# A change to a kernel

A Trainium2 kernel in raw Bass. Each change is traced through the code before it is run; then its result is given, and at the end why.

## The inputs

From the reference program:

~~~python
D_MODEL = 2048
BATCH = 1
SEQ = 256
DEPTH = 4
N_MIXERS = 4
N_SSD = (DEPTH + 3) // 4
N_FOX = (DEPTH + 2) // 4
N_MLA = (DEPTH + 1) // 4
N_S5 = DEPTH // 4
ALPHA = (2.0 * DEPTH) ** 0.25
BETA = (8.0 * DEPTH) ** -0.25
LN_EPS = 1e-5
RMS_EPS = 1e-6
Q_BLOCK = 128
SSD_EXPAND = 2
SSD_D_INNER = SSD_EXPAND * D_MODEL
SSD_HEADDIM = 64
SSD_HEADS = SSD_D_INNER // SSD_HEADDIM
SSD_GROUPS = 8
SSD_STATE = 128
SSD_CONV = 4
SSD_CHUNK = 128
SSD_CONV_DIM = SSD_D_INNER + 2 * SSD_GROUPS * SSD_STATE
SSD_IN_DIM = SSD_D_INNER + SSD_CONV_DIM + SSD_HEADS
DT_PROJ_SCALE = 0.1
FOX_HEADS = 16
FOX_HEAD_DIM = D_MODEL // FOX_HEADS
FOX_WIDTH = FOX_HEADS * FOX_HEAD_DIM
FOX_IN_DIM = 4 * FOX_WIDTH + FOX_HEADS
FGATE_PROJ_SCALE = 0.1
MLA_HEADS = 16
MLA_Q_RANK = 512
MLA_KV_RANK = 512
MLA_NOPE = 128
MLA_ROPE = 64
MLA_V = 128
MLA_WIDTH = MLA_HEADS * MLA_V
MLA_IN_DIM = MLA_Q_RANK + MLA_KV_RANK + MLA_ROPE + MLA_WIDTH
ROPE_BASE = 10000.0
S5_WIDTH = D_MODEL
S5_GROUP = 16
def setup_inputs(seed=0):
    out = dict(first_inputs(seed))
    for name, value in second_inputs(seed + 1).items():
        if name != "x":
            out[name + "_2"] = value
    return out
def setup_inputs(seed=0):
    import zlib
    import numpy as np
    out = dict(_drawn_inputs(seed))
    spreads = {}
    factors = {'ssd_conv_b': 5.59,
     'ssd_norm_w': 8.0,
     'mla_q_norm': 8.0,
     'mla_kv_norm': 8.0,
     's5_lambda_re': 64.0,
     's5_lambda_im': 64.0,
     's5_log_step': 64.0,
     's5_b_re': 64.0,
     's5_b_im': 64.0,
     's5_c_re': 64.0,
     's5_c_im': 64.0,
     's5_d': 6.666,
     's5_w_glu': 2.892,
     's5_b_glu': 8.0,
     'g_mix_2': 3.149,
     'diff_lambda_2': 4.531,
     'diff_subln_2': 5.566,
     'g_cross_2': 8.0,
     'g_mem_2': 8.0,
     'g_ffn_2': 4.094,
     'conv_b_2': 28.654,
     'g_final_2': 7.703}
    for name, (base, spread) in spreads.items():
        noise = np.random.default_rng([zlib.crc32(name.encode()), seed]).standard_normal(out[name].shape)
        drawn = base * np.exp(spread * noise) if base else spread * noise
        out[name] = jnp.asarray(drawn.astype(out[name].dtype))
    for name, factor in factors.items():
        out[name] = (out[name] * factor).astype(out[name].dtype)
    return out
~~~

## The kernel

This version passes the check below. Parts that the changes do not touch are left out, as marked.

~~~python
from contextlib import ExitStack
import numpy as np
import concourse.bass as bass
from concourse import mybir
F32 = mybir.dt.float32
F32R = mybir.dt.float32r
I32 = mybir.dt.int32
ACT = mybir.ActivationFunctionType
ALU = mybir.AluOpType
AX = mybir.AxisListType
P = 128
T = 256
TT = T // P
D = 2048
KC = D // P
N = 512
SLOT = 4 * N
RAWS = 2
PARTS = 4
LEAD = 3
# ... lines 21 to 24 left out
SSD_GROUPS, SSD_HEADS, SSD_INNER = 8, 64, 4096
# ... lines 26 to 29 left out
FOX_SLOT = SSD_GROUPS * 16 + 1
MLA_SLOT = FOX_SLOT + 4 * 20 + 1
S5_SLOT = MLA_SLOT + 9 + 4 * 12
CKV_SLOT = S5_SLOT + 64
MIX_SLOT = CKV_SLOT + 8
CROSS_SLOT = MIX_SLOT + 8 * 12
FFN_SLOT = CROSS_SLOT + 8
# ... lines 37 to 39 left out
    at = [0]
# ... lines 41 to 214 left out
class At:
    def __init__(self, first, step=0, it=None):
        self.first, self.step, self.it = first, step, it
    def plus(self, k):
        return At(self.first + k, self.step, self.it)
    def half(self):
        assert self.step % 2 == 0
        return At(self.first // 2, self.step // 2, self.it)
    def times(self, k):
        return At(self.first * k, self.step * k, self.it)
    def value(self):
        return self.first if self.it is None else self.it * self.step + self.first
def wait(engine, sem, at, k=0):
    at = at.plus(k) if isinstance(at, At) else At(at + k)
    if at.it is not None:
        assert at.step + at.first > 0
        engine.wait_ge(sem, at.value())
    elif at.first > 0:
        engine.wait_ge(sem, at.first)
class Claims:
# ... lines 235 to 242 left out
    def claim(self, pair):
        if self.it is None:
            self.used[pair] += 1
            return At(self.used[pair] - 1)
        self.local[pair] += 1
        return At(self.used[pair] - self.start * self.step[pair] + self.local[pair] - 1, self.step[pair], self.it)
# ... lines 249 to 251 left out
def program(nc, a, keep):
# ... lines 253 to 256 left out
    acc = sb("acc", [P, TT, D])
    XH = sb("XH", [P, KC, T], F32R)
    XL = sb("XL", [P, KC, T], F32R)
    raw = sb("raw", [P, RAWS, SLOT])
    WH = sb("WH", [P, PARTS, SLOT], F32R)
    WL = sb("WL", [P, PARTS, SLOT], F32R)
# ... lines 263 to 405 left out
    bank = [banks[:, i, :] for i in range(8)]
# ... lines 407 to 411 left out
    raw_loaded = [sem(f"raw_loaded{i}") for i in range(RAWS)]
    hi_ready = sem("hi_ready")
    lo_ready = sem("lo_ready")
    slots_used = sem("slots_used")
    free = [sem("pair0_free"), sem("pair1_free")]
# ... lines 417 to 419 left out
    src_ready = sem("src_ready")
# ... lines 421 to 423 left out
    half_done = sem("half_done")
# ... lines 425 to 484 left out
    headl_ready = sem("headl_ready")
# ... lines 486 to 551 left out
    def slot_width(n):
        r = n.first + n.step - MIX_SLOT
        if not 0 <= r < CROSS_SLOT - MIX_SLOT:
            return SLOT
        return 4 * 384 if r < 8 or (r - 8) % 12 < 8 else 2 * N
    EARLY = {x + LEAD for x in (FOX_SLOT, MLA_SLOT, S5_SLOT, MIX_SLOT, CROSS_SLOT, FFN_SLOT)}
    def split_high(act, n, early=False):
        if n.it is None and (n.first >= SLOTS or (n.first in EARLY and not early)):
            return
        wait(act, raw_loaded[n.first % RAWS], n.half().times(16), 16)
        wait(act, slots_used, n, 1 - PARTS)
        at = slice(0, slot_width(n))
        nc.scalar.activation(WH[:, n.first % PARTS, at], raw[:, n.first % RAWS, at], ACT.Copy).then_inc(hi_ready, 1)
    def split_low(dve, n, early=False):
        if n.it is None and (n.first >= SLOTS or (n.first in EARLY and not early)):
            return
        wait(dve, hi_ready, n, 1)
# ... lines 569 to 574 stand in the diff
        place = n.first % PARTS
        wh = WH[:, place, 0:chunks * width].rearrange("p (k n) -> p k n", k=chunks)
        wl = WL[:, place, 0:chunks * width].rearrange("p (k n) -> p k n", k=chunks)
        lo, hi = cols or (0, width)
        for k in only or range(chunks):
            for tt in tts:
                out = pairs[pair][tt][:, lo:hi]
                at = slice(tt * P, tt * P + P)
                start, stop = first and k == 0, last and k == chunks - 1
# ... lines 584 to 586 left out
        if done:
            ins.then_inc(slots_used, 1)
    def products_across(pe, n, pair, s, ks=range(4)):
        wait(pe, lo_ready, n, 1)
        place = n.first % PARTS
        wh = WH[:, place, :].rearrange("p (k n) -> p k n", k=4)
        wl = WL[:, place, :].rearrange("p (k n) -> p k n", k=4)
        for k in ks:
            for c in range(4):
                out = banks[:, 2 * pair + c // 2, (c % 2) * T:(c % 2) * T + T]
                at = slice(c * P, c * P + P)
                start, stop = s == 0 and k == 0 and c % 2 == 0, s == 3 and k == 3 and c % 2 == 1
                nc.tensor.matmul(out, wh[:, k, at], XH[:, 4 * s + k, :], start=start, stop=False)
                nc.tensor.matmul(out, wl[:, k, at], XH[:, 4 * s + k, :], start=False, stop=False)
                ins = nc.tensor.matmul(out, wh[:, k, at], XL[:, 4 * s + k, :], start=False, stop=stop)
        if ks[-1] == 3:
            ins.then_inc(slots_used, 1)
# ... lines 604 to 626 stand in the diff
        return ins
    def first_products(pe, claims, n, width, pair, i, source):
        wait(pe, free[pair], claims.claim(pair))
        for s in range(3):
            pe.wait_ge(xl_ready, 8 * i + s + 1)
            products(pe, n.plus(s), 4, width, pair, s == 0, False, k0=4 * s, tts=(0,), done=False)
        turn_groups(pe, i, source, 4, 6)
        for s in range(3):
            pe.wait_ge(xl_ready, 8 * i + 4 + s + 1)
            products(pe, n.plus(s), 4, width, pair, s == 0, False, k0=4 * s, tts=(1,))
            if s < 2:
                turn_groups(pe, i, source, 6 + s, 7 + s)
        pe.wait_ge(xl_ready, 8 * i + 8)
        products(pe, n.plus(3), 4, width, pair, False, True, k0=12)
    def add_half(dve, slot, tt, c):
        if tt == 0:
            half_count[0] += 1
            dve.wait_ge(half_done, half_count[0])
        else:
            dve.wait_ge(slots_used, slot + c + 1)
        at = acc[:, tt, c * N:c * N + N]
        ins = nc.vector.tensor_tensor(at, at, bank[c][:, :], ALU.add)
        if c % 2:
            ins.then_inc(free[c // 2], 1)
# ... lines 651 to 653 left out
    def add_out(dve, n, c, pair):
        wait(dve, slots_used, n, c + 1)
        for tt in range(TT):
            at = acc[:, tt, c * N:c * N + N]
            ins = nc.vector.tensor_tensor(at, at, pairs[pair][tt][:, :], ALU.add)
        ins.then_inc(free[pair], 1)
    def evacuate(act, dst, pair, n, width=N):
        wait(act, slots_used, n, 1)
        for tt in range(TT):
            ins = nc.scalar.activation(dst[:, tt, 0:width], pairs[pair][tt][:, 0:width], ACT.Copy)
        ins.then_inc(free[pair], 1)
# ... lines 665 to 669 left out
    def narrow_products(pe, n, out):
        wait(pe, lo_ready, n, 1)
        place = n.first % PARTS
        wh = WH[:, place, :].rearrange("p (k n) -> p k n", k=KC)
        wl = WL[:, place, :].rearrange("p (k n) -> p k n", k=KC)
# ... lines 675 to 678 left out
        ins.then_inc(slots_used, 1)
    def turn_groups(pe, i, source, lo, hi):
        for q in range(lo, hi):
# ... lines 682 to 685 left out
            else:
                pe.wait_ge(src_ready, 4 * turn_after[i] + 2 * tt + c // 8 + 1)
            wait(pe, xl_ready, 8 * i + q - 3)
            for k in range(4):
                ins = nc.tensor.transpose(bank[4 + q % 4][:, k * P:k * P + P],
                                          source[:, tt, (c + k) * P:(c + k + 1) * P], ident)
            ins.then_inc(xt_done, 1)
    def turn_high(act, i, lo=0, hi=8):
        for q in range(lo, hi):
            tt, c = q // 4, 4 * (q % 4)
            if i == 5:
                act.wait_ge(slots_used, CKV_SLOT + 2 * (q % 4) + 2)
# ... lines 698 to 700 left out
    def turn_low(dve, i, lo=0, hi=8):
        for q in range(lo, hi):
            tt, c = q // 4, 4 * (q % 4)
            dve.wait_ge(xh_ready, 8 * i + q + 1)
            at = (slice(None), slice(c, c + 4), slice(tt * P, tt * P + P))
            nc.vector.tensor_tensor(XL[at], bank[4 + q % 4][:, :].rearrange("p (k t) -> p k t", k=4),
                                    XH[at].bitcast(F32), ALU.subtract).then_inc(xl_ready, 1)
    def scale_residual(dve):
        for tt in range(TT):
            nc.vector.tensor_scalar(acc[:, tt, :], acc[:, tt, :], ALPHA, None, ALU.mult)
        dve.drain()
    turn_after = {0: 0, 1: 0, 2: 1, 3: 2, 4: 3, 5: 5, 6: 6, 7: 7}
    HALVES = [(tt, slice(h * D // 2, (h + 1) * D // 2)) for tt in range(TT) for h in range(2)]
    def statistics(dve, source, c):
# ... lines 715 to 743 stand in the diff
        split_high(act, At(slot + 2 + LEAD))
        if i is not None:
            turn_high(act, i, 2, 4)
        split_high(act, At(slot + 3 + LEAD))
        if i is not None:
            split_high(act, At(slot + 4 + LEAD), True)
            turn_high(act, i, 4, 8)
    def aggregate(dve, tt, of=stats):
# ... lines 752 to 754 left out
    def layer_norm(r):
        def norm(dve, tt):
# ... lines 757 to 760 left out
            for at in halves:
                nc.vector.scalar_tensor_tensor(acc[:, tt, at], acc[:, tt, at], mv[:, tt, 0:1], gain[:, at],
                                               ALU.subtract, ALU.mult)
            dve.drain()
            dve.wait_ge(pow_done, ask("pow"))
            for at in halves:
                nc.vector.scalar_tensor_tensor(acc[:, tt, at], acc[:, tt, at], powout[:, tt:tt + 1], offs[:, at],
                                               ALU.mult, ALU.add).then_inc(src_ready, 1)
        return norm
    def rms_norm(r, source, target):
        def norm(dve, tt, of=stats):
            aggregate(dve, tt, of)
            one = slice(tt, tt + 1)
# ... lines 774 to 779 left out
            for t, at in HALVES:
                if t == tt:
                    nc.vector.scalar_tensor_tensor(target[:, tt, at], source[:, tt, at], powout[:, one], gain[:, at],
                                                   ALU.mult, ALU.mult).then_inc(src_ready, 1)
        return norm
    def power(pool, count, lo=0, hi=TT):
# ... lines 786 to 795 stand in the diff
    for r in range(1, 10):
        loads += 32 if r in LAYER_NORMS else 16
        norm_count[r] = loads
    def load_norm(pool, r):
        if r > 1:
            pool.wait_ge(src_ready, 4 * (r - 1))
# ... lines 802 to 804 left out
    def ssd_tensor(pe, claims):
# ... lines 806 to 828 left out
        def group(g, n, first):
            if first:
                first_products(pe, claims, n, 256, 0, 0, acc)
            else:
                wait(pe, free[0], claims.claim(0))
# ... lines 834 to 840 left out
            wait(pe, free[1], claims.claim(1))
# ... lines 842 to 846 left out
            wait(pe, free[0], claims.claim(0))
# ... lines 848 to 852 left out
            for k in range(6):
                for tt in range(TT):
                    source = natx[:, tt, k * P:k * P + P] if k < 4 else natbc[:, tt, (k - 4) * P:(k - 3) * P]
                    ins = nc.tensor.transpose(bank[4 + k // 2][:, (k % 2) * T + tt * P:(k % 2) * T + tt * P + P],
                                              source, ident)
# ... lines 858 to 891 left out
        last_products(pe, claims, FOX_SLOT - 4, 1, acc)
    def ssd_scalar(act):
# ... lines 894 to 964 left out
        wait(act, slots_used, FOX_SLOT - 4)
        high_out(At(SSD_GROUPS - 1))
        last_splits(act, FOX_SLOT - 4, 1)
    def nwg(g, k):
        if g.it is None:
            return nw[:, 4 * g.first + k:4 * g.first + k + 1]
        return nw[:, bass.ds(g.it * 4 + (4 * g.first + k), 1)]
    def ssd_vector(dve):
        dve.wait_ge(params_loaded, 16 * 5)
        nc.vector.tensor_scalar(hrow[:, :], hrow[:, :], 0.5, None, ALU.mult)
        def time_steps(n):
            wait(dve, slots_used, n, 1)
# ... lines 977 to 983 left out
            nc.vector.scalar_tensor_tensor(acsT, acsT, -1.0, t2, ALU.add, ALU.subtract)
# ... lines 985 to 987 left out
            nc.vector.tensor_tensor(t3, t3, acsT, ALU.subtract)
# ... lines 989 to 1004 left out
        def heads(x, g, lo=0, n=E8):
            if g.it is None:
# ... lines 1007 to 1012 left out
        def low_out(g):
            wait(dve, yh_ready, g, 1)
            for k in range(4):
                ins = nc.vector.scalar_tensor_tensor(
                    YL[:, k, :], bank[6 + k // 2][:, (k % 2) * T:(k % 2) * T + T], nwg(g, k),
                    YH[:, k, :].bitcast(F32), ALU.mult, ALU.subtract)
            ins.then_inc(yl_ready, 1)
        def seg(g, k):
# ... lines 1021 to 1024 left out
            for e in range(4):
                h = 4 * half + e
                ins = nc.vector.tensor_scalar(decay[:, k % 2, e, :], arow[:, h, c * P:c * P + P],
                                              acsg[:, c, h:h + 1], 0.0, ALU.subtract, ALU.min)
# ... lines 1029 to 1034 left out
        def group(g, n, first):
# ... lines 1036 to 1045 left out
            if g.it is None:
                xs = slice(4 * g.first, 4 * g.first + 4)
                bc = slice(32 + g.first, 48, 8)
# ... lines 1049 to 1144 left out
        last_out(dve, FOX_SLOT - 4, 1, layer_norm(1))
    def load_decay_rows(pool, g):
        if g.it is None:
# ... lines 1148 to 1163 left out
    MLA_HEAD, MIX_HEAD, CROSS_HEAD = 16, 32, 48
# ... lines 1165 to 1169 left out
    def pick(at):
        return slice(at.first, at.first + 1) if at.it is None else bass.ds(at.value(), 1)
# ... lines 1172 to 1177 left out
        for j, at in enumerate((0, K_AT[kind])):
# ... lines 1179 to 1185 left out
    def scores(pe, m, kind):
# ... lines 1187 to 1190 left out
        for c in range(2 if kind == "diff" else 1):
            rows = slice(64 * c, 64 * c + 64) if kind == "diff" else slice(0, P)
            for q, lo, keys in ((0, 0, P), (1, P, T)):
                at = slice(q * P, q * P + P)
                out = bank[5 + c][:, lo:lo + keys]
                ins = nc.tensor.matmul(out, qk[rows, 0, at], qk[rows, 1, 0:keys], start=True, stop=kind != "mla")
# ... lines 1197 to 1199 left out
    def turn_probs(pe, m, kind):
        if kind == "diff":
            wait(pe, mixed_ready, m, 1 - MIX_HEAD)
# ... lines 1203 to 1208 left out
    def values(pe, m, p, kind):
        wait(pe, probT_ready, m, 1)
        wait(pe, headl_ready, m)
# ... lines 1212 to 1217 left out
        for tt in range(TT):
            ins = nc.tensor.transpose(bank[7][:, T + tt * P:T + tt * P + P], yh[:, tt, :], ident)
        ins.then_inc(headT_done, 1)
    def head_to_sbuf(act, m, p, pair, n, kind):
        wait(act, slots_used, n, 1)
        wait(act, head_ready, m, -1)
        for tt in range(TT):
            ins = nc.scalar.activation(nat[:, p, tt, 0:WIDTH[kind]], pairs[pair][tt][:, 0:WIDTH[kind]], ACT.Copy)
        ins.then_inc(free[pair], 1)
# ... lines 1227 to 1250 left out
    def logits(dve, m, kind):
        if kind == "fox":
            dve.drain()
            for q, lo, keys in ((0, 0, P), (1, P, T)):
                nc.vector.scalar_tensor_tensor(
                    bias[:, lo:lo + keys], mask[:, lo:lo + keys], cumq[:, q, pick(m)],
                    cumk[:, pick(m), 0:keys].rearrange("p h t -> p (h t)"), ALU.add, ALU.subtract)
# ... lines 1258 to 1261 left out
        else:
            added = toep[:, pick(m.plus(-MIX_HEAD)), :].rearrange("p h t -> p (h t)")
            if kind == "diff" and m.it is None:
# ... lines 1265 to 1278 left out
    def mix_maps(dve, m):
# ... lines 1280 to 1287 left out
        for q, lo, keys in ((0, 0, P), (1, P, T)):
            ins = nc.vector.scalar_tensor_tensor(prob[:, lo:lo + keys], prob[:, lo:lo + keys], rsum[:, 0, q:q + 1],
                                                 prob2[:, lo:lo + keys], ALU.mult, ALU.subtract)
# ... lines 1291 to 1298 left out
    def head_output(dve, m, p, kind, place):
# ... lines 1300 to 1304 left out
        for tt in range(TT):
# ... lines 1306 to 1322 left out
        wait(dve, pow_done, m, 1 - MIX_HEAD + POWERS_BEFORE_MIX)
        for tt in range(TT):
            ins = nc.vector.tensor_scalar(yh[:, tt, :], yh[:, tt, :], powout[:, tt:tt + 1], None, ALU.mult)
        ins.then_inc(head_ready, 1)
    def head_low(dve, m, place, kind):
        wait(dve, headh_ready, m, 1)
        nc.vector.scalar_tensor_tensor(YL[:, place, :], bank[7][:, T:2 * T],
                                       subg[:, 0:1] if kind == "diff" else HEAD_SCALE[kind],
                                       YH[:, place, :].bitcast(F32), ALU.mult, ALU.subtract).then_inc(headl_ready, 1)
    def fox_tensor(pe, claims):
# ... lines 1333 to 1341 left out
        def body(m, n, first):
            o = 0
            for h in range(4):
                pair, p = h % 2, h % 2
                before, two = not (first and h == 0), not (first and h < 2)
                if first and h == 0:
                    first_products(pe, claims, n, N, pair, 1, acc)
                else:
                    wait(pe, free[pair], claims.claim(pair))
# ... lines 1351 to 1368 left out
                if h == 1 and not first:
                    o = 4
                    wait(pe, headl_ready, m)
                    for c in range(4):
                        out_products_of(pe, claims, n.plus(8), c, c % 2)
        body(At(0), At(FOX_SLOT), True)
        with pe.Fori(1, 4) as it:
            claims.loop(it, (4, 4))
# ... lines 1377 to 1397 stand in the diff
        if kind == "mla":
            dve.wait_ge(head_nat, m + 1)
# ... lines 1400 to 1409 stand in the diff
            act.wait_ge(act_asked, served_act[0])
            nc.scalar.activation(f2[:, :], f2[:, :], ACT.Exp, scale=-1.0)
            act.drain()
            nc.scalar.activation(f3[:, :], f2[:, :], ACT.Ln, bias=1.0).then_inc(act_done, 1)
        def body(m, n, first):
# ... lines 1415 to 1433 left out
        body(At(0), At(FOX_SLOT), True)
        with act.Fori(1, 4) as it:
            body(At(0, 4, it), At(FOX_SLOT - 3, 20, it), False)
        last_heads_scalar(act, FOX_HEADS - 1, "fox", MLA_SLOT - 4, 2)
    def fox_vector(dve):
        def forget_gates(n):
            dve.wait_ge(params_loaded, 16 * 6)
            wait(dve, slots_used, n, 1)
# ... lines 1442 to 1448 left out
            nc.vector.scalar_tensor_tensor(lf[:, :], lf[:, :], -1.0, f2[:, :], ALU.add, ALU.subtract)
# ... lines 1450 to 1452 left out
            nc.vector.tensor_tensor(f3[:, :], f3[:, :], lf[:, :], ALU.subtract)
            dve.drain()
            nc.vector.scalar_tensor_tensor(lf[:, :], f1[:, :], 0.0, f3[:, :], ALU.min, ALU.subtract)
# ... lines 1456 to 1497 left out
        body(At(0), At(FOX_SLOT), True)
        with dve.Fori(1, 4) as it:
            body(At(0, 4, it), At(FOX_SLOT - 3, 20, it), False)
        last_heads_vector(dve, FOX_HEADS - 1, "fox", MLA_SLOT - 4, 2, layer_norm(2))
# ... lines 1502 to 1504 left out
    def mla_tensor(pe, claims):
        first_products(pe, claims, At(MLA_SLOT), N, 0, 2, acc)
        wait(pe, free[1], claims.claim(1))
        for s in range(4):
            products(pe, At(MLA_SLOT + 4 + s), 4, N, 1, s == 0, s == 3, k0=4 * s)
        narrow_products(pe, At(MLA_SLOT + 8), bank[5][:, 0:T])
        pe.wait_ge(kpe_rows, 1)
        for tt in range(TT):
# ... lines 1513 to 1523 left out
        for tt in range(TT):
# ... lines 1525 to 1527 left out
        def up(n, m, pair):
            wait(pe, free[pair], claims.claim(pair))
            products(pe, n, 4, 448, pair, True, True, LH, LL, cols=(0, 192), done=False)
            products(pe, n, 4, 448, pair, True, True, LH, LL, k0=4, cols=(192, 448))
        def body(m, n, first):
# ... lines 1533 to 1538 left out
            wait(pe, free[1], claims.claim(1))
# ... lines 1540 to 1563 left out
            if not first:
                wait(pe, headl_ready, m)
# ... lines 1566 to 1578 left out
            turn_head(pe, m)
            up(o.plus(1), m, 1)
            values(pe, m.plus(1), 1, "mla")
            turn_qk(pe, m.plus(2), 0, "mla")
        body(At(MLA_HEAD), At(MLA_SLOT + 9), True)
        with pe.Fori(1, 4) as it:
# ... lines 1585 to 1596 stand in the diff
        nc.scalar.activation(cossin[:, 1, :, :], ang[:, :, :], ACT.Sin)
        nc.scalar.activation(cossin[:, 0, :, :], ang[:, :, :], ACT.Sin, scale=0.5).then_inc(act_done, 1)
        act.wait_ge(par_loaded, 16)
        nc.scalar.activation(tmp5[:, TMP, :], par5[:, LSTEP, :], ACT.Exp).then_inc(step_ready, 1)
        for j in range(2):
            for s in range(4):
                split_high(act, At(MLA_SLOT + 4 * j + s + LEAD))
            evacuate(act, lat[:, j, :, :], j, At(MLA_SLOT + 4 * j + 3))
        split_high(act, At(MLA_SLOT + 8 + LEAD))
# ... lines 1606 to 1648 left out
        body(At(MLA_HEAD), At(MLA_SLOT + 9), At(0), True)
# ... lines 1650 to 1653 left out
        with act.Fori(1, 4) as it:
            body(At(MLA_HEAD, 4, it), At(MLA_SLOT + 5, 12, it), At(0, 1, it), False)
        head_high(act, At(MIX_HEAD - 3), 1, "mla")
        exponentials(act, At(MIX_HEAD - 2), "mla")
        last_heads_scalar(act, MIX_HEAD - 1, "mla", S5_SLOT - 4, 3)
    def rotate(source, lo, target):
        x1, x2 = source[:, :, lo:lo + 32], source[:, :, lo + 32:lo + 64]
# ... lines 1661 to 1666 left out
        nc.vector.tensor_tensor(target[:, :, 0:32], target[:, :, 0:32], rt[:, :, 0:32], ALU.subtract)
        return nc.vector.tensor_tensor(target[:, :, 32:64], target[:, :, 32:64], rt[:, :, 32:64], ALU.add)
    def mla_vector(dve):
# ... lines 1670 to 1672 left out
        for tt in range(TT):
# ... lines 1674 to 1680 left out
        for s in range(8):
            split_low(dve, At(MLA_SLOT + s + LEAD))
# ... lines 1683 to 1689 left out
        dve.wait_ge(slots_used, MLA_SLOT + 9)
        nc.vector.tensor_copy(kpeT[:, :], bank[5][0:64, 0:T]).then_inc(kpe_rows, 1)
        split_low(dve, At(MLA_SLOT + 8 + LEAD))
# ... lines 1693 to 1708 left out
        for j in range(2):
            for tt in range(TT):
                dve.wait_ge(lath_ready, 2 * j + tt + 1)
                at = (slice(None), slice(4 * j, 4 * j + 4), slice(tt * P, tt * P + P))
                nc.vector.tensor_tensor(LL[at], bank[4 + 2 * j + tt][:, :].rearrange("p (k t) -> p k t", k=4),
                                        LH[at].bitcast(F32), ALU.subtract).then_inc(latl_ready, 1)
# ... lines 1715 to 1773 left out
        body(At(MLA_HEAD), At(MLA_SLOT + 9), At(0), True)
        with dve.Fori(1, 4) as it:
            body(At(MLA_HEAD, 4, it), At(MLA_SLOT + 5, 12, it), At(0, 1, it), False)
        m = At(MIX_HEAD - 2)
# ... lines 1778 to 1781 left out
        last_heads_vector(dve, MIX_HEAD - 1, "mla", S5_SLOT - 4, 3, layer_norm(3))
    def whole_turns(dve, x, k):
        nc.vector.tensor_scalar(k, x, 1 / TWO_PI, MAGIC, ALU.mult, ALU.add)
        dve.drain()
        nc.vector.tensor_scalar(k, k, MAGIC, None, ALU.subtract)
# ... lines 1787 to 1797 left out
    def s5_tensor(pe, claims):
        def across(i, ks=range(4)):
            pair, s = BLOCK5[i]
            if s == 0 and ks[0] == 0:
                wait(pe, free[pair], claims.claim(pair))
            if i >= 32 and ks[0] == 0:
                pe.wait_ge(y5l_ready, s + 1)
            products_across(pe, At(S5_SLOT + i), pair, s, ks)
# ... lines 1806 to 1844 left out
        turn_groups(pe, 3, acc, 4, 6)
        for i in range(4):
            pe.wait_ge(xl_ready, 28 + i + 1)
            across(i)
            if i < 2:
                turn_groups(pe, 3, acc, 6 + i, 7 + i)
# ... lines 1851 to 1867 left out
        def outs(j, i, swap=0):
            pe.wait_ge(o5l_ready, j + 1)
            for c in range(4):
                out_products_of(pe, claims, At(S5_SLOT + i), c, (c + swap) % 2)
        def gate(j, i, pair):
            wait(pe, free[pair], claims.claim(pair))
            for s in range(4):
                products_across(pe, At(S5_SLOT + i + s), pair, s)
# ... lines 1876 to 1886 left out
    def s5_scalar(act):
# ... lines 1888 to 1930 left out
        def keep_z(b):
            act.wait_ge(slots_used, n + 16 + 4 * b + 4)
            pair = b % 2
            nc.scalar.activation(z5[:, 4 * b:4 * b + 4, :].rearrange("p c t -> p (c t)"),
                                 banks[:, 2 * pair:2 * pair + 2, :].rearrange("p b n -> p (b n)"),
                                 ACT.Copy).then_inc(free[pair], 1)
# ... lines 1937 to 1939 left out
        act.wait_ge(slots_used, n + 4)
# ... lines 1941 to 1944 left out
        stack(0, (1, 4), range(16)).then_inc(free[0], 1)
        for c in range(CHUNKS5):
            if c == 14:
                act.wait_ge(slots_used, n + 32)
# ... lines 1949 to 1955 left out
            if 2 <= c < 8:
                if c % 2 == 0:
                    act.wait_ge(slots_used, n + 4 * b + 4)
                    stack(b, (0, 4), range(8))
                else:
                    stack(b, (0, 4), range(8, 16)).then_inc(free[b % 2], 1)
# ... lines 1962 to 1983 left out
        def glu(j, pair, last):
            nc.scalar.activation(tz5[:, :, :], z5[:, 4 * j:4 * j + 4, :], ACT.Tanh, scale=0.5).then_inc(ztanh_ready, 1)
            act.wait_ge(slots_used, n + last + 1)
# ... lines 1987 to 1989 left out
            ins.then_inc(free[pair], 1)
            act.drain().then_inc(gtanh5_ready, 1)
        def high_gated(j, last):
            act.wait_ge(o5_ready, j + 1)
            if last:
                act.wait_ge(slots_used, n + last)
# ... lines 1996 to 2018 left out
    def s5_vector(dve):
# ... lines 2020 to 2090 left out
        def lows(q):
            dve.wait_ge(y5h_ready, q + 1)
            at = (slice(None), slice(4 * q, 4 * q + 4), slice(None))
            nc.vector.tensor_tensor(XL[at], uy5[at], XH[at].bitcast(F32), ALU.subtract).then_inc(y5l_ready, 1)
# ... lines 2095 to 2132 left out
        def low_gated(j):
            dve.wait_ge(o5h_ready, j + 1)
            nc.vector.tensor_tensor(YL[:, :, :], q5[:, :, :], YH[:, :, :].bitcast(F32), ALU.subtract).then_inc(o5l_ready, 1)
# ... lines 2136 to 2154 left out
        slot = CKV_SLOT - 4
# ... lines 2156 to 2162 left out
        for tt in range(TT):
# ... lines 2164 to 2236 left out
    def s5_pool(pool):
        pool.wait_ge(src_ready, 12)
# ... lines 2239 to 2263 left out
    def memory_tensor(pe, claims):
        for j in range(2):
            wait(pe, free[j], claims.claim(j))
# ... lines 2267 to 2273 left out
        wait(pe, free[1], claims.claim(1))
# ... lines 2275 to 2282 left out
    def memory_scalar(act):
# ... lines 2284 to 2296 left out
        ins.then_inc(free[1], 1)
# ... lines 2298 to 2313 left out
        for tt in range(TT):
# ... lines 2315 to 2343 left out
    def mix_tensor(pe, claims):
        def body(m, n, kind, before, first):
            for h in range(2):
# ... lines 2347 to 2349 left out
                wait(pe, free[h], claims.claim(h))
# ... lines 2351 to 2366 left out
            if not first:
                wait(pe, headl_ready, m)
# ... lines 2369 to 2380 left out
    def mix_scalar(act):
# ... lines 2382 to 2395 left out
        with act.Fori(1, 3) as it:
            body(At(MIX_HEAD, 2, it), At(MIX_SLOT - 4, 12, it), "diff", "diff", False)
        body(At(MIX_HEAD + 6), At(MIX_SLOT + 32), "flat", "diff", False)
        with act.Fori(4, 8) as it:
            body(At(MIX_HEAD, 2, it), At(MIX_SLOT - 4, 12, it), "flat", "flat", False)
        last_heads_scalar(act, CROSS_HEAD - 1, "flat", CROSS_SLOT - 4, 6, 2)
    def mix_vector(dve):
# ... lines 2403 to 2423 left out
        body(At(MIX_HEAD), At(MIX_SLOT), "diff", "diff", True)
        with dve.Fori(1, 3) as it:
            body(At(MIX_HEAD, 2, it), At(MIX_SLOT - 4, 12, it), "diff", "diff", False)
        body(At(MIX_HEAD + 6), At(MIX_SLOT + 32), "flat", "diff", False)
        with dve.Fori(4, 8) as it:
            body(At(MIX_HEAD, 2, it), At(MIX_SLOT - 4, 12, it), "flat", "flat", False)
        asked["pow"] += 6
        last_heads_vector(dve, CROSS_HEAD - 1, "flat", CROSS_SLOT - 4, 6, rms_norm(7, acc, src), 2)
# ... lines 2432 to 2437 left out
    def cross_tensor(pe, claims):
        first_products(pe, claims, At(CROSS_SLOT), N, 0, 6, src)
# ... lines 2440 to 2460 left out
        wait(pe, free[1], claims.claim(1))
# ... lines 2462 to 2476 left out
        last_products(pe, claims, CROSS_SLOT + 4, 7, src)
    def cross_scalar(act):
        for s in range(4):
            split_high(act, At(CROSS_SLOT + s + LEAD))
        evacuate(act, nat[:, 0, :, :], 0, At(CROSS_SLOT + 3))
# ... lines 2482 to 2493 left out
        last_splits(act, CROSS_SLOT + 4, 7)
    def cross_vector(dve):
        for s in range(4):
            split_low(dve, At(CROSS_SLOT + s + LEAD))
# ... lines 2498 to 2514 left out
        for tt in range(TT):
# ... lines 2516 to 2518 left out
        ins.then_inc(free[1], 1)
        dve.drain().then_inc(co_nat, 1)
        dve.wait_ge(coh_ready, 1)
        for b in range(2):
            nc.vector.tensor_tensor(YL[:, 2 * b:2 * b + 2, :].rearrange("p h t -> p (h t)"), bank[4 + b][:, :],
                                    YH[:, 2 * b:2 * b + 2, :].bitcast(F32).rearrange("p h t -> p (h t)"), ALU.subtract)
        dve.drain().then_inc(col_ready, 1)
        last_out(dve, CROSS_SLOT + 4, 7, rms_norm(8, acc, src))
    FF_BLOCKS = DFF // N
    def ffn_tensor(pe, claims):
        def turn_block(source, b):
            for k in range(4):
                for tt in range(TT):
                    ins = nc.tensor.transpose(bank[b + k // 2][:, (k % 2) * T + tt * P:(k % 2) * T + tt * P + P],
                                              source[:, tt, k * P:k * P + P], ident)
# ... lines 2534 to 2537 left out
        def body(i, n, first):
            if first:
                first_products(pe, claims, n, N, 0, 7, src)
            else:
                wait(pe, free[0], claims.claim(0))
# ... lines 2543 to 2551 left out
            else:
                wait(pe, free[1], claims.claim(1))
# ... lines 2554 to 2557 left out
            if not first:
                for c in range(1, 4):
                    out_products_of(pe, claims, n.plus(4), c, 1 - c % 2)
                wait(pe, free[1], claims.claim(1))
# ... lines 2562 to 2564 left out
        body(At(0), At(FFN_SLOT), True)
        with pe.Fori(1, FF_BLOCKS) as it:
            claims.loop(it, (3, 3))
            body(At(0, 1, it), At(FFN_SLOT - 4, 12, it), False)
# ... lines 2569 to 2571 left out
        last_products(pe, claims, SLOTS - 4, None, None)
    def ffn_scalar(act):
# ... lines 2574 to 2596 left out
        body(At(0), At(FFN_SLOT), True)
        with act.Fori(1, FF_BLOCKS) as it:
            body(At(0, 1, it), At(FFN_SLOT - 4, 12, it), False)
        high(At(FF_BLOCKS - 1))
        last_splits(act, SLOTS - 4, None)
    def ffn_vector(dve):
# ... lines 2603 to 2610 left out
        def low(i):
            wait(dve, fh_ready, i, 1)
            nc.vector.tensor_tensor(YL[:, :, :], hh[:, :, :], YH[:, :, :].bitcast(F32), ALU.subtract).then_inc(fl_ready, 1)
        def body(i, n, first):
            dve.drain()
            at = i.times(4)
            at = slice(0, 4) if at.it is None else bass.ds(at.value(), 4)
# ... lines 2618 to 2651 left out
        body(At(0), At(FFN_SLOT), True)
        with dve.Fori(1, FF_BLOCKS) as it:
            body(At(0, 1, it), At(FFN_SLOT - 4, 12, it), False)
        hidden(At(FF_BLOCKS - 1))
        low(At(FF_BLOCKS - 1))
        last_out(dve, SLOTS - 4, None, rms_norm(9, acc, src))
    block = keep.enter_context(nc.Block())
    @block.sync
    def _(sp):
        for tt in range(TT):
            sp.dma_start(acc[:, tt, :], a["x"][tt * P:tt * P + P, :]).then_inc(x_loaded[tt], 16)
        for s in range(RAWS):
            sp.dma_start(raw[:, s, :], a["stream"][s]).then_inc(raw_loaded[s], 16)
        with sp.Fori(1, SLOTS // RAWS) as it:
            for s in range(RAWS):
                sp.wait_ge(lo_ready, it * RAWS + (s + 1 - RAWS))
                sp.dma_start(raw[:, s, :], a["stream"][bass.ds(it * RAWS + s, 1), :, :].rearrange("s p n -> (s p) n")).then_inc(raw_loaded[s], 16)
        sp.wait_ge(lo_ready, SLOTS - RAWS)
        sp.dma_start(raw[:, (SLOTS - 1) % RAWS, :], a["stream"][SLOTS - 1]).then_inc(raw_loaded[(SLOTS - 1) % RAWS], 16)
        for tt in range(TT):
            sp.wait_ge(src_ready, 32 + 2 * tt + 2)
# ... lines 2673 to 2675 left out
    def _(pool):
        pool.dma_start(con[:, :], a["con"]).then_inc(params_loaded, 16)
        pool.dma_start(hrow[:, :], a["ssd_rows"].rearrange("o h -> (o h)").partition_broadcast(P)).then_inc(params_loaded, 16)
        pool.dma_start(hcol[:, :], a["ssd_cols"]).then_inc(params_loaded, 16)
        pool.dma_start(cw[:, :, :], a["ssd_taps"]).then_inc(params_loaded, 16)
        pool.dma_start(nw[:, :], a["ssd_norm"]).then_inc(params_loaded, 16)
        load_norm(pool, 1)
# ... lines 2683 to 2689 stand in the diff
        pool.wait_ge(cum_stored, 16)
# ... lines 2691 to 2697 stand in the diff
        pool.dma_start(par5, a["s5_par"]).then_inc(par_loaded, 16)
        served_pool[0] += 1
        power(pool, served_pool[0], 0, 4)
        s5_powers(pool)
        pool.wait_ge(headl_ready, MIX_HEAD)
        pool.dma_start(d5[:, :], a["s5_d"]).then_inc(s5_loaded, 16)
        pool.dma_start(bg5[:, :], a["s5_bglu"]).then_inc(s5_loaded, 16)
        nc.gpsimd.memset(bs5[:, :, :, :, :].rearrange("p x j s i -> p (x j s i)"), 0.0)
# ... lines 2706 to 2721 stand in the diff
    @block.scalar
    def _(act):
        turn_high(act, 0, 0, 4)
        for n in range(LEAD):
            split_high(act, At(n))
# ... lines 2727 to 2762 left out
    def _(pe):
        claims = Claims()
        turn_groups(pe, 0, acc, 0, 4)
# ... lines 2766 to 2785 left out
~~~

## The check

Each version is built for the chip and then run in the instruction-level simulator with its race detector on. The run must end, and the outputs must be finite and agree with the reference within bounds. A version can fail by a data race, a semaphore race, a deadlock, NaN or inf, wrong values, a read of memory that it has not written, or a refusal by the build. The simulator fills memory that was never written with NaN and refuses most reads of bytes that still belong to an earlier tile.

## Change 1, to the kernel above

~~~diff
--- before.py
+++ after.py
@@ -569,6 +569,14 @@
         at = slice(0, slot_width(n))
         nc.vector.tensor_tensor(WL[:, n.first % PARTS, at], raw[:, n.first % RAWS, at],
                                 WH[:, n.first % PARTS, at].bitcast(F32), ALU.subtract).then_inc(lo_ready, 1)
+    def first_lows(pool, slot, r):
+        pool.wait_ge(src_ready, 4 * (r - 1) + 2)
+        for n in range(slot, slot + 2):
+            pool.wait_ge(hi_ready, n + 1)
+            pool.wait_ge(lo_ready, n)
+            at = slice(0, slot_width(At(n)))
+            nc.gpsimd.tensor_tensor(WL[:, n % PARTS, at], raw[:, n % RAWS, at], WH[:, n % PARTS, at].bitcast(F32),
+                                    ALU.subtract).then_inc(lo_ready, 1)
     def products(pe, n, chunks, width, pair, first, last, xh=XH, xl=XL, k0=0, cols=None, done=True, only=None,
                  tts=range(TT)):
         wait(pe, lo_ready, n, 1)
@@ -604,23 +612,29 @@
     def out_products_of(pe, claims, n, c, pair, chunks=4, first=0):
         wait(pe, free[pair], claims.claim(pair))
         products(pe, n.plus(c), chunks, N, pair, True, True, YH, YL, k0=first)
-    def last_products(pe, claims, slot, i, source, chunks=4):
+    def begin_half(pe, claims, slot, chunks, begun, c, upto):
+        if begun[c] == 0 and c % 2 == 0:
+            wait(pe, free[c // 2], claims.claim(c // 2))
+        half_products(pe, At(slot + c), chunks, bank[c][:, :], 0, range(begun[c], upto))
+        begun[c] = upto
+    def last_products(pe, claims, slot, i, source, chunks=4, begun=(0, 0, 0, 0)):
         for tt in range(TT):
             for c in range(4):
-                if c % 2 == 0:
+                if c % 2 == 0 and (tt or not begun[c]):
                     wait(pe, free[c // 2], claims.claim(c // 2))
-                half_products(pe, At(slot + c), chunks, bank[c][:, :], tt).then_inc(slots_used if tt else half_done, 1)
+                rest = range(0 if tt else begun[c], chunks)
+                half_products(pe, At(slot + c), chunks, bank[c][:, :], tt, rest).then_inc(slots_used if tt else half_done, 1)
                 if tt == 1 and c == 2 and i is not None:
                     turn_groups(pe, i, source, 0, 2)
         if i is not None:
             turn_groups(pe, i, source, 2, 4)
-    def half_products(pe, n, chunks, out, tt):
+    def half_products(pe, n, chunks, out, tt, ks):
         wait(pe, lo_ready, n, 1)
         place = n.first % PARTS
         wh = WH[:, place, 0:chunks * N].rearrange("p (k n) -> p k n", k=chunks)
         wl = WL[:, place, 0:chunks * N].rearrange("p (k n) -> p k n", k=chunks)
         at = slice(tt * P, tt * P + P)
-        for k in range(chunks):
+        for k in ks:
             nc.tensor.matmul(out, YH[:, k, at], wh[:, k, :], start=k == 0, stop=False)
             nc.tensor.matmul(out, YH[:, k, at], wl[:, k, :], start=False, stop=False)
             ins = nc.tensor.matmul(out, YL[:, k, at], wh[:, k, :], start=False, stop=k == chunks - 1)
@@ -715,29 +729,30 @@
         dve.drain()
         for tt in range(TT):
             nc.vector.bn_stats(stats[:, tt, c, :], source[:, tt, c * N:c * N + N])
-    def last_out(dve, slot, i, norm):
-        split_low(dve, At(slot + LEAD))
+    def last_out(dve, slot, i, norm, begun=False):
+        if not begun:
+            split_low(dve, At(slot + LEAD))
         for c in range(4):
             add_half(dve, slot, 0, c)
         norm(dve, 0)
         add_half(dve, slot, 1, 0)
-        split_low(dve, At(slot + 1 + LEAD))
         if i is not None:
             turn_low(dve, i, 0, 2)
         add_half(dve, slot, 1, 1)
-        split_low(dve, At(slot + 2 + LEAD))
         if i is not None:
             turn_low(dve, i, 2, 4)
-        split_low(dve, At(slot + 3 + LEAD))
         add_half(dve, slot, 1, 2)
         add_half(dve, slot, 1, 3)
         norm(dve, 1)
         if i is not None:
+            dve.wait_ge(lo_ready, slot + 3 + LEAD)
+            split_low(dve, At(slot + 3 + LEAD))
             turn_low(dve, i, 4, 6)
             split_low(dve, At(slot + 4 + LEAD), True)
             turn_low(dve, i, 6, 8)
-    def last_splits(act, slot, i):
-        split_high(act, At(slot + LEAD))
+    def last_splits(act, slot, i, begun=False):
+        if not begun:
+            split_high(act, At(slot + LEAD))
         split_high(act, At(slot + 1 + LEAD))
         if i is not None:
             turn_high(act, i, 0, 2)
@@ -786,10 +801,12 @@
         wait(pool, pow_asked, count)
         nc.gpsimd.tensor_tensor(powout[:, lo:hi], powin[:, lo:hi], con[:, C_NHALF:C_NHALF + hi - lo],
                                 ALU.pow).then_inc(pow_done, 1)
-    def norm_powers(pool):
+    def norm_powers(pool, slot=None, r=None):
         for tt in range(TT):
             served_pool[0] += 1
             power(pool, served_pool[0], tt, tt + 1)
+            if tt == 0 and slot is not None:
+                first_lows(pool, slot, r)
     LAYER_NORMS = (1, 2, 3, 5)
     norm_count = {}
     loads = 0
@@ -1377,21 +1394,33 @@
             body(At(0, 4, it), At(FOX_SLOT - 3, 20, it), False)
             claims.end(3)
         last_heads_tensor(pe, claims, FOX_HEADS - 1, "fox", MLA_SLOT - 4, 2, acc)
-    def last_heads_tensor(pe, claims, m, kind, slot, i, source, chunks=4):
+    def last_heads_tensor(pe, claims, m, kind, slot, i, source, chunks=4, begun=None):
+        begun = begun or [0, 0, 0, 0]
+        def begin(c, upto):
+            begin_half(pe, claims, slot, chunks, begun, c, upto)
         turn_head(pe, At(m - 1))
         turn_qk(pe, At(m), m % 2, kind)
+        if chunks == 4:
+            pe.wait_ge(headl_ready, m - 1)
+            begin(0, 2)
         scores(pe, At(m), kind)
+        pe.wait_ge(headl_ready, m)
+        begin(0, chunks - 1)
+        begin(1, chunks - 1)
         turn_probs(pe, At(m), kind)
+        begin(2, chunks - 1)
         values(pe, At(m), m % 2, kind)
+        begin(3, chunks - 1)
         turn_head(pe, At(m))
         pe.wait_ge(headl_ready, m + 1)
-        last_products(pe, claims, slot, i, source, chunks)
+        last_products(pe, claims, slot, i, source, chunks, begun)
     def last_heads_scalar(act, m, kind, slot, i, places=4):
         place = m % places
         head_high(act, At(m - 1), (m - 1) % places, kind)
+        split_high(act, At(slot + LEAD))
         exponentials(act, At(m), kind)
         head_high(act, At(m), place, kind)
-        last_splits(act, slot, i)
+        last_splits(act, slot, i, True)
     def last_heads_vector(dve, m, kind, slot, i, norm, places=4):
         place = m % places
         head_low(dve, At(m - 1), (m - 1) % places, kind)
@@ -1400,10 +1429,11 @@
             rotate(nat[:, m % 2, :, :], 128, qpe).then_inc(rope_ready, 1)
         qk_to_sbuf(dve, At(m), kind)
         logits(dve, At(m), kind)
+        split_low(dve, At(slot + LEAD))
         probs_to_sbuf(dve, At(m), kind)
         head_output(dve, At(m), m % 2, kind, place)
         head_low(dve, At(m), place, kind)
-        last_out(dve, slot, i, norm)
+        last_out(dve, slot, i, norm, True)
     def fox_scalar(act):
         def forget_gates():
             served_act[0] += 1
@@ -1585,12 +1615,16 @@
             claims.loop(it, (5, 4))
             body(At(MLA_HEAD, 4, it), At(MLA_SLOT + 5, 12, it), False)
             claims.end(3)
-        m = At(MIX_HEAD - 2)
+        m, begun = At(MIX_HEAD - 2), [0, 0, 0, 0]
         scores(pe, m, "mla")
         turn_head(pe, m.plus(-1))
+        wait(pe, headl_ready, m, -1)
+        begin_half(pe, claims, S5_SLOT - 4, 4, begun, 0, 1)
+        begin_half(pe, claims, S5_SLOT - 4, 4, begun, 1, 1)
         turn_probs(pe, m, "mla")
+        begin_half(pe, claims, S5_SLOT - 4, 4, begun, 2, 1)
         values(pe, m, 0, "mla")
-        last_heads_tensor(pe, claims, MIX_HEAD - 1, "mla", S5_SLOT - 4, 3, acc)
+        last_heads_tensor(pe, claims, MIX_HEAD - 1, "mla", S5_SLOT - 4, 3, acc, 4, begun)
     def mla_scalar(act):
         served_act[0] += 1
         act.wait_ge(act_asked, served_act[0])
@@ -2683,7 +2717,7 @@
         pool.wait_ge(params_loaded, 80)
         ssd_pool(pool)
         pool.dma_start(fcol[:, :], a["fox_bias"]).then_inc(params_loaded, 16)
-        norm_powers(pool)
+        norm_powers(pool, FOX_SLOT, 1)
         load_norm(pool, 2)
         pool.wait_ge(gate_rows, 1)
         pool.dma_start(cum_dram, cumT[:, :]).then_inc(cum_stored, 16)
@@ -2691,7 +2725,7 @@
         pool.wait_ge(cum_done, 1)
         pool.dma_start(cumk[:, 2:FOX_HEADS, :].rearrange("p h t -> p (h t)"),
                        cum_dram[2:FOX_HEADS, :].rearrange("h t -> (h t)").partition_broadcast(P)).then_inc(cumk_loaded, 16)
-        norm_powers(pool)
+        norm_powers(pool, MLA_SLOT, 2)
         load_norm(pool, 3)
         pool.dma_start(angi[:, :], a["positions"]).then_inc(params_loaded, 16)
         pool.dma_start(latw[:, :], a["lat_w"].rearrange("o h -> (o h)").partition_broadcast(P)).then_inc(params_loaded, 16)
@@ -2706,16 +2740,16 @@
         nc.gpsimd.memset(cs5[:, :, :, :, :].rearrange("p x j n i -> p (x j n i)"), 0.0)
         nc.gpsimd.memset(halfpi[:, :], np.pi / 2)
         pool.drain().then_inc(zeroed, 1)
-        norm_powers(pool)
+        norm_powers(pool, S5_SLOT, 3)
         s5_pool(pool)
         pool.wait_ge(bs_ready, 16)
         pool.wait_ge(csel_ready, 16)
         load_norm(pool, 4)
         memory_pool(pool)
         mix_pool(pool)
-        norm_powers(pool)
+        norm_powers(pool, CROSS_SLOT, 7)
         load_norm(pool, 8)
-        norm_powers(pool)
+        norm_powers(pool, FFN_SLOT, 8)
         load_norm(pool, 9)
         pool.dma_start(fw[:, :, :], a["ff_taps"]).then_inc(fw_loaded, 16)
         norm_powers(pool)
~~~

### Trace

1. Hunks in order.
 - `first_lows` (new, Pool): reads `raw`, `WH`, writes `WL` for two slots, increments `lo_ready`.
 - `begin_half` (new, PE), `last_products`, `half_products(..., ks)`: banks 0-3, `free`, `half_done`, `slots_used`.
 - `last_out`, `last_splits`: two `split_low` calls dropped, one moved after `norm(dve, 1)`, the first made conditional on `begun`.
 - `norm_powers(pool, slot, r)`: calls `first_lows` after the tt=0 power.
 - `last_heads_tensor/scalar/vector`: early partial products, earlier high and low of slot+3.
 - `mla_tensor` tail: chunk 0 of columns 0, 1, 2 begun one head earlier.
 - Pool block: slots FOX/1, MLA/2, S5/3, CROSS/7, FFN/8; the final call stays bare.

2. Which lows moved? With slot = FOX_SLOT-4 and LEAD 3, the old `last_out` split slot+3..slot+6, which is FOX-1..FOX+2, then FOX+3 early. Pool now does `range(slot, slot + 2)` from FOX, so FOX and FOX+1. DVE keeps FOX-1, FOX+2 and FOX+3. None is lost or doubled. The FFN end has n >= SLOTS, where `split_low` returned at once, and its `norm_powers(pool)` has no slot. The caller with CROSS_SLOT+4 reaches FFN_SLOT, matching `norm_powers(pool, FFN_SLOT, 8)`. Widths are `SLOT` outside the MIX range, and all five starts lie outside it.

3. Can two incrementers of `lo_ready` confuse a wait? Pool does `pool.wait_ge(lo_ready, n)` with n=FOX: lows 0..FOX-1 are finished. It increments to FOX+1, waits for FOX+1, and increments to FOX+2. DVE's next increment is behind `dve.wait_ge(lo_ready, slot + 3 + LEAD)` = FOX+2. DVE's previous one is FOX-1, which Pool waited for. The sequence is totally ordered, so each value has one meaning.

4. Are Pool's memory accesses ordered? `hi_ready >= n+1` comes from ACT, which first waited `raw_loaded` and `slots_used` n+1-PARTS. So the PE reads of `WL[:, n % PARTS]` for n-4 are finished. SP refills raw for slot m after `lo_ready` m-1; for m=FOX+2 that is FOX+1, Pool's first increment. PE waits `lo_ready` n+1, and ACT overwrites WH only after `slots_used`. All accesses are chained. Pool touches SBUF only, and the `powout` accesses around it are at other addresses, so the unsynchronised cores the Trainium skill describes under GPSIMD have nothing to collide on. Subtract over 2048 fp32 elements is an ordinary elementwise operation there. The Trainium skill does not say whether a Pool write in F32R form is treated differently from DVE's; `raw` and the bitcast `WH` are the same operands DVE used.

5. Does `src_ready` 4*(r-1)+2 arrive? `norm(dve, 0)` increments twice after `pow_done` for tt=0, which Pool served just before calling `first_lows`. For r=1 the target is 2, for r=3 it is 10, for r=7 it is 26, for r=8 it is 30. `turn_after` {3:2, 6:6, 7:7} gives the same bases 8, 24, 28.

6. Can Pool's block on the second power deadlock? Power tt=1 waits for `hi_ready` FOX+2.
 - ACT: `split_high(FOX)` needs `slots_used` slot+1; `turn_high(0,2)` needs PE's transposes; `split_high(FOX+1)` needs `slots_used` slot+2.
 - PE: tt=1 needs `free[0]` and `free[1]`, given by `add_half` tt=0 before `norm(dve, 0)`; column 3 needs low slot+3, which is already split. The transposes after c==2 need `src_ready` of tt=0.
 - DVE before `norm(dve, 1)`: turn_low 0..3 needs ACT's `turn_high(2,4)`, behind `split_high(FOX+1)`, whose raw load needs `lo_ready` FOX.
 None waits on Pool's second power. The chain ends.

7. After `norm(dve, 1)`: low FOX+2 needs hi FOX+2, with raw loaded at `lo_ready` FOX+1 (Pool) and `slots_used` slot+3. ACT then does early FOX+3: load at `lo_ready` FOX+2 (Pool), `slots_used` slot+4. `turn_high(4,8)` needs PE's `turn_groups(4,6)`, after first products s=0..2, which need low FOX+2, issued by DVE ahead of `turn_low(4,6)`. DVE's early low FOX+3 needs only ACT's earlier split. The order closes, with no cycle.

8. Early high and low of slot+3 (`last_heads_scalar`, `last_heads_vector`). ACT waits `slots_used` slot and raw slot+3, loaded at `lo_ready` slot+2. Lows run consecutively and slot+3 is the next one, so slot..slot+2 precede. ACT is then past `head_high(m-1)`, which follows PE's `turn_head(m-1)`, itself after the body's products. Neither PE nor DVE needs `exponentials(m)` to get there. DVE's low stands after `logits`, and ACT's high stands before `exponentials`. The non-head callers keep `begun=False` and split inside `last_out`/`last_splits`.

9. Which chunks do the begun products read? Head h lies at place h % 4, low-ready when `headl_ready` is h+1. For fox m=15: wait 14 covers heads ..13, so places 0 and 1: `begin(0, 2)` reads k 0,1. Wait 15 covers head 14: upto 3 reads k 2. For mla: `wait(pe, headl_ready, m, -1)` at m=30 gives 29, head 28, place 0: upto 1. For chunks=2, m=47, places 2: wait 47 gives head 46 at place 0, upto 1. Nothing is read early. ACT's `head_high(m)` writes the remaining place only.

10. Can these new `headl_ready` waits hang? `values(m-1)` already waits `headl_ready` m-1. The wait for m stands after `scores(m)` and before `turn_probs`; `head_low(m-1)` is DVE's first line in `last_heads_vector`, fed by `head_high(m-1)` and `turn_head(m-1)`, both earlier. In mla, PE's `values(m.plus(1))` of the last body already waited for 29.

11. Claims and banks. c=0 claims pair 0, c=2 pair 1, once, guarded by `begun[c] == 0`; `last_products` skips when `begun[c]` is nonzero at tt=0 and claims again at tt=1. The total matches the old one. Column 1 follows column 0 and column 3 follows column 2 in every sequence. The last evacuations sit in the scalar and vector bodies; the fox, mla and mix scalar tails show no `head_to_sbuf` after them, so `free[1]` is reachable before `values`. The bank bodies of `turn_probs` and `values` are left out; visible head work uses banks 5, 6, 7 and pairs use 0-3.

12. PSUM groups: start only at k == 0, each column in its own bank, so the clear (whole 2 KiB bank, as the Trainium skill states under PSUM) hits no other open group. Transposes and scores between go to other banks. Stop comes at k == chunks-1 in `last_products`, with `range(begun[c], chunks)` = {3} or {1}, never empty; mla goes 1, 2, 3 for column 0 and 1, 3 for 1 and 2. `ins` is always bound.

13. Low of column 3: `begin(3, ...)` waits `lo_ready` slot+4. DVE's `split_low(slot+3)` precedes `probs_to_sbuf`, which `values(m)` already needed, so PE is not blocked.

14. Nothing fails in the printed lines. The riskiest new access is Pool's write of `WL` with a shared `lo_ready`; it is closed by `pool.wait_ge(lo_ready, n)` and `dve.wait_ge(lo_ready, slot + 3 + LEAD)`. The residue is the F32R write on Pool and the left-out bank lines. The forecast is a pass.

Verdict before the run: it passes the check (chance of passing: 87 in 100).

### Result

The version passed the check. It also gave the right result on a Trainium2 chip.

## Why change 1 passed

A near version deadlocked:

~~~text
DeadlockException: Deadlock detected!
simulate(): machine quiescent with 35 timeline(s) still parked — deadlock:
  core 0 I-139: parked on SemWait { wait: SyncWait { sync_type: semaphore, id: 132, ant_name: Some("gate_rows"), wait_mode: sem_ge_imm, wait_value: Some(1), wait_reg: None }, receive_overhead_ns: 8 }
  core 0 I-17066: parked on SemWait { wait: SyncWait { sync_type: semaphore, id: 103, ant_name: Some("lo_ready"), wait_mode: sem_ge_reg, wait_value: None, wait_reg: Some("SP_tmp_61") }, receive_overhead_ns: 0 }
[cut]
~~~

From that version to this one:

~~~diff
--- before.py
+++ after.py
@@ -746,7 +746,7 @@
         norm(dve, 1)
         if i is not None:
-            turn_low(dve, i, 4, 6)
             dve.wait_ge(lo_ready, slot + 3 + LEAD)
             split_low(dve, At(slot + 3 + LEAD))
+            turn_low(dve, i, 4, 6)
             split_low(dve, At(slot + 4 + LEAD), True)
             turn_low(dve, i, 6, 8)
~~~

The easiest place to break is the tail of `last_out`, where DVE now does `split_low(dve, At(slot + 3 + LEAD))` after `norm(dve, 1)`. With `slot` = `FOX_SLOT - 4` that is slot `FOX_SLOT + 2`. PE's `first_products` needs it at s=2, where `products` waits `lo_ready` for `FOX_SLOT + 3`. Only afterwards does PE run `turn_groups(pe, i, source, 4, 6)`, which feeds ACT's `turn_high(act, i, 4, 8)` and so the `xh_ready` that DVE's `turn_low(dve, i, 4, 6)` waits for. The low must therefore precede that `turn_low` on DVE's in-order queue, and in this version it does.

The near version put `turn_low(dve, i, 4, 6)` first. DVE then waits for ACT, ACT for PE, and PE for the low behind DVE's own wait: a cycle. The printed part of the message names only two of the 35 parked timelines. The `gate_rows` wait is likely Pool's `pool.wait_ge(gate_rows, 1)`, past its first `norm_powers`. The `lo_ready` wait through `SP_tmp_61` is likely SP's refill loop. Both would then be downstream of the cycle at the first junction. In the kernel before the change this low stood before `add_half(dve, slot, 1, 2)`, which protected it. The rule, a wait cycle over in-order queues, comes from the code; the message confirms a deadlock.

The trace in hindsight. The forecast was right. Step 7 decided it: first products s=0..2 "need low FOX+2, issued by DVE ahead of `turn_low(4,6)`", exactly the order that the near version reversed. Step 14 ranked the shared `lo_ready` as riskiest and did not name this order there. Steps 11 and 12 rested partly on left-out lines for the banks of `turn_probs` and `values`. The result settles that doubt for this program, and also the doubt in step 4 about Pool writing an F32R tile, since the version passed the simulator and gave the right result on the chip.

To carry over. When a producer step is moved later on one engine's queue, trace each wait that now stands before it through the other engines, and check that none needs the moved step's own increment.
